# A change to a kernel

A Trainium2 kernel in Tile. Each change is traced through the code before it is run; then its result is given, and at the end why.

## The inputs

From the reference program:

~~~python
D_MODEL = 1024
BATCH = 1
SEQ = 512
DEPTH = 1
CHUNK = 64
Q_BLOCK = 128
N_MEM = 256
MIX_WIDTH = D_MODEL
FOX_WIDTH = MIX_WIDTH // 2
HGRN_WIDTH = MIX_WIDTH - FOX_WIDTH
FOX_HEAD_DIM = 64
FOX_HEADS = FOX_WIDTH // FOX_HEAD_DIM
HGRN_KEY_DIM = 128
HGRN_HEADS = HGRN_WIDTH // HGRN_KEY_DIM
HGRN_VAL_DIM = HGRN_WIDTH // HGRN_HEADS
X_HEADS = 4
X_HEAD_DIM = D_MODEL // X_HEADS
D_FF = 4 * D_MODEL
EPS = 1e-6
SPLITS = (FOX_WIDTH, FOX_WIDTH, FOX_WIDTH, FOX_HEADS, HGRN_WIDTH, HGRN_WIDTH, HGRN_WIDTH, HGRN_WIDTH)
IN_COLS = sum(SPLITS)
kernel_name = "hymba_fox_hgrn2_memory_block"
_drawn_inputs = setup_inputs
def setup_inputs(seed: int = 0) -> dict:
    key = jax.random.key(seed)
    ks = jax.random.split(key, 20)
    nrm = lambda k, shape, s: jax.random.normal(k, shape, jnp.float32) * s
    gain = lambda k, shape: 1.0 + 0.02 * jax.random.normal(k, shape, jnp.float32)
    return {
        "x": nrm(ks[0], (BATCH, SEQ, D_MODEL), 1.0),
        "mem": nrm(ks[1], (BATCH, N_MEM, D_MODEL), 1.0),
        "norm_mix_g": gain(ks[2], (DEPTH, D_MODEL)),
        "w_in": nrm(ks[3], (DEPTH, D_MODEL, IN_COLS), D_MODEL ** -0.5),
        "fox_f_bias": 1.0 + 0.1 * jax.random.normal(ks[4], (DEPTH, FOX_HEADS), jnp.float32),
        "hgrn_lb_logits": nrm(ks[5], (DEPTH + 1, HGRN_WIDTH), 0.1),
        "hgrn_norm_g": gain(ks[6], (DEPTH, HGRN_VAL_DIM)),
        "w_out": nrm(ks[7], (DEPTH, MIX_WIDTH, D_MODEL), MIX_WIDTH ** -0.5),
        "norm_x_g": gain(ks[8], (DEPTH, D_MODEL)),
        "norm_mem_g": gain(ks[9], (DEPTH, D_MODEL)),
        "w_xq": nrm(ks[10], (DEPTH, D_MODEL, D_MODEL), D_MODEL ** -0.5),
        "w_xkv": nrm(ks[11], (DEPTH, D_MODEL, 2 * D_MODEL), D_MODEL ** -0.5),
        "w_xo": nrm(ks[12], (DEPTH, D_MODEL, D_MODEL), D_MODEL ** -0.5),
        "norm_ff_g": gain(ks[13], (DEPTH, D_MODEL)),
        "w1": nrm(ks[14], (DEPTH, D_MODEL, D_FF), D_MODEL ** -0.5),
        "w2": nrm(ks[15], (DEPTH, D_FF, D_MODEL), D_FF ** -0.5),
        "final_norm_g": gain(ks[16], (D_MODEL,)),
    }
def setup_inputs(seed=0):
    import zlib
    import numpy as np
    out = dict(_drawn_inputs(seed))
    spreads = {}
    factors = {'norm_mix_g': 3.644,
     'fox_f_bias': 2.781,
     'hgrn_lb_logits': 8.0,
     'hgrn_norm_g': 6.769,
     'norm_x_g': 8.0,
     'norm_mem_g': 8.0,
     'norm_ff_g': 11.574,
     'final_norm_g': 8.212}
    for name, (base, spread) in spreads.items():
        noise = np.random.default_rng([zlib.crc32(name.encode()), seed]).standard_normal(out[name].shape)
        drawn = base * np.exp(spread * noise) if base else spread * noise
        out[name] = __import__('jax').numpy.asarray(drawn.astype(out[name].dtype))
    for name, factor in factors.items():
        out[name] = (out[name] * factor).astype(out[name].dtype)
    return out
~~~

## The kernel

This version passes the check below.

~~~python
from collections import deque
from contextlib import ExitStack
import concourse.bass as bass
import concourse.tile as tile
from concourse import mybir
from concourse._compat import with_exitstack
from concourse.masks import make_identity
F32 = mybir.dt.float32
R = mybir.dt.float32r
U8 = mybir.dt.uint8
AF = mybir.ActivationFunctionType
ALU = mybir.AluOpType
AX = mybir.AxisListType
P = 128
S = 512
NT = S // P
D = 1024
KC = D // P
M = 256
WT = 256
FH = 8
FD = 64
DFF = 4096
HG = 512
EPS = 1e-6
H1, H2, B0 = 1.6, 1.6, 3.0
GF = 5
WARM = 7
A1, A2 = 1.4, 1.2
X1, X2, X3, X4 = 1.5, 2.5, 1.5, 2.0
NEG = -3.0e38
@with_exitstack
def emit(
    ctx: ExitStack,
    tc: tile.TileContext,
    x: bass.AP,
    mem: bass.AP,
    norm_mix_g: bass.AP,
    w_in: bass.AP,
    fox_f_bias: bass.AP,
    hgrn_lb_logits: bass.AP,
    hgrn_norm_g: bass.AP,
    w_out: bass.AP,
    norm_x_g: bass.AP,
    norm_mem_g: bass.AP,
    w_xq: bass.AP,
    w_xkv: bass.AP,
    w_xo: bass.AP,
    norm_ff_g: bass.AP,
    w1: bass.AP,
    w2: bass.AP,
    final_norm_g: bass.AP,
    out: bass.AP,
):
    nc = tc.nc
    te, ve, ac, gp = nc.tensor, nc.vector, nc.scalar, nc.gpsimd
    x, mem, w_in, w_out = x[0], mem[0], w_in[0], w_out[0]
    w_xq, w_xkv, w_xo, w1, w2 = w_xq[0], w_xkv[0], w_xo[0], w1[0], w2[0]
    out = out[0]
    cp = ctx.enter_context(tc.tile_pool(name="cp", bufs=1))
    wrp = ctx.enter_context(tc.tile_pool(name="wrp", bufs=2))
    whp = ctx.enter_context(tc.tile_pool(name="whp", bufs=2))
    wlp = ctx.enter_context(tc.tile_pool(name="wlp", bufs=2))
    ap_ = ctx.enter_context(tc.tile_pool(name="ap", bufs=4))
    s4p = ctx.enter_context(tc.tile_pool(name="s4p", bufs=12))
    k4p = ctx.enter_context(tc.tile_pool(name="k4p", bufs=4))
    q2p = ctx.enter_context(tc.tile_pool(name="q2p", bufs=4))
    t3p = ctx.enter_context(tc.tile_pool(name="t3p", bufs=2))
    t2p = ctx.enter_context(tc.tile_pool(name="t2p", bufs=10))
    s3p = ctx.enter_context(tc.tile_pool(name="s3p", bufs=4))
    smp = ctx.enter_context(tc.tile_pool(name="smp", bufs=24))
    drp = ctx.enter_context(tc.tile_pool(name="drp", bufs=1, space=bass.MemoryType.DRAM))
    mmp = ctx.enter_context(tc.tile_pool(name="mmp", bufs=3, space=bass.MemoryType.PSUM))
    pvp = ctx.enter_context(tc.tile_pool(name="pvp", bufs=1, space=bass.MemoryType.PSUM))
    scp = ctx.enter_context(tc.tile_pool(name="scp", bufs=2, space=bass.MemoryType.PSUM))
    trp = ctx.enter_context(tc.tile_pool(name="trp", bufs=2, space=bass.MemoryType.PSUM))
    def act_tile(name):
        return ap_.tile([P, KC, S], R, tag="act", name=name)
    def s4(shape, name, dt=F32):
        return s4p.tile([P] + shape, dt, tag="s4", name=name)
    def k4(shape, name, dt=F32):
        return k4p.tile([P] + shape, dt, tag="k4", name=name)
    def q2(name):
        return q2p.tile([P, S], R, tag="q2", name=name)
    def t3(name):
        return t3p.tile([P, S], F32, tag="t3", name=name)
    def t2(name, dt=F32, shape=(S,)):
        return t2p.tile([P] + list(shape), dt, tag="t2", name=name)
    def sm(n, name):
        if n > 8:
            return s3p.tile([P, n], F32, tag="s3", name=name, padded_shape=[P, 32])
        return smp.tile([P, n], F32, tag="sm", name=name, padded_shape=[P, 8])
    def mm(name, shape=(S,)):
        return mmp.tile([P] + list(shape), F32, tag="mm", name=name)
    def pvt(name):
        return pvp.tile([P, S], F32, tag="pv", name=name)
    def sc(name, shape=(S,)):
        return scp.tile([P] + list(shape), F32, tag="sc", name=name)
    def tr(name, shape=(S,)):
        return trp.tile([P] + list(shape), F32, tag="tr", name=name)
    def f(a):
        return a.bitcast(F32)
    def panel(w, n0):
        return [(slice(0, WT), w[:, n0 : n0 + WT].rearrange("(k p) n -> p k n", p=P))]
    specs = []
    for n0 in (2056, 2312, 1544, 1800, 2568, 2824, 3080, 3336):
        specs.append(panel(w_in, n0))
    specs[4].append((slice(WT, WT + FH), w_in[:, 1536:1544].rearrange("(k p) n -> p k n", p=P)))
    for p in range(4):
        specs.append(
            [
                (slice(0, P), w_in[:, p * P : (p + 1) * P].rearrange("(k p) n -> p k n", p=P)),
                (slice(P, 2 * P), w_in[:, 512 + p * P : 512 + (p + 1) * P].rearrange("(k p) n -> p k n", p=P)),
            ]
        )
        if p % 2 == 0:
            specs.append(panel(w_in, 1024 + p // 2 * WT))
    for j in range(4):
        specs.append(panel(w_xkv, D + j * WT))
    for j in range(4):
        specs.append(panel(w_xkv, j * WT))
    for w in (w_out, w_xq, w_xo):
        for j in range(4):
            specs.append(panel(w, j * WT))
    NG = DFF // HG
    def up_panel(g, j):
        specs.append(panel(w1, g * HG + j * WT))
    def down_panels(g):
        for j in range(2):
            specs.append([(None, w2[g * HG : (g + 1) * HG, j * S : (j + 1) * S].rearrange("(k p) n -> p k n", p=P))])
    up_panel(0, 0)
    for g in range(NG):
        if g < NG - 1:
            up_panel(g, 1)
            up_panel(g + 1, 0)
        if g == NG - 2:
            up_panel(NG - 1, 1)
        down_panels(g)
    stream = []
    state = {"used": 0}
    def load_next(parts=2, between=None):
        i = len(stream)
        if i >= len(specs):
            return []
        spec = specs[i]
        wide = spec[0][0] is None
        nw = max(sl.stop for sl, _ in spec) if not wide else S
        shape = [P, 4, S] if wide else [P, KC, nw]
        pad = [P, 4, S + 2 * FH] if wide else [P, KC, WT + FH]
        hi = whp.tile(shape, R, tag="wh", name=f"wh{i}", padded_shape=pad)
        lo = wlp.tile(shape, R, tag="wl", name=f"wl{i}", padded_shape=pad)
        stream.append((hi, lo))
        nh, nk = shape[1] // 2, shape[1] // parts
        raws = []
        def part(q):
            ks = slice(q * nk, (q + 1) * nk)
            if q * nk % nh == 0:
                raws.append(wrp.tile([P, nh, shape[2]], F32, tag="wr", name=f"wr{i}{q}", padded_shape=[P, nh, pad[2]]))
            raw = raws[-1][:, q * nk % nh : q * nk % nh + nk, :]
            for sl, src in spec:
                nc.sync.dma_start(raw if wide else raw[:, :, sl], src[:, ks, :])
            if between is not None:
                between(q)
            def split():
                ac.activation(hi[:, ks, :], raw, AF.Copy)
                ve.tensor_tensor(lo[:, ks, :], raw, f(hi[:, ks, :]), ALU.subtract)
            return split
        return [part(q) for q in range(parts)]
    def next_panel():
        while len(stream) < min(state["used"] + 2, len(specs)):
            for split in load_next():
                split()
        r = stream[state["used"]]
        state["used"] += 1
        return r
    def chunk(t, k, sl):
        if isinstance(t, list):
            n = KC // len(t)
            return t[k // n][:, k % n, sl]
        return t[:, k, sl]
    def gemm_fm(ps, wt, col, ahi, alo, n=S, order=range(KC)):
        whi, wlo = wt
        sl = slice(col, col + P)
        for n_, k in enumerate(order):
            hi, lo = chunk(ahi, k, slice(0, n)), chunk(alo, k, slice(0, n))
            te.matmul(ps, whi[:, k, sl], hi, start=n_ == 0, stop=False)
            te.matmul(ps, whi[:, k, sl], lo, start=False, stop=False)
            te.matmul(ps, wlo[:, k, sl], hi, start=False, stop=n_ == KC - 1)
            yield 3 * n / 2400
    def gemm_tm(ps, wt, ahi, alo, tb, nk=KC):
        whi, wlo = wt
        sl = slice(tb * P, (tb + 1) * P)
        for k in range(nk):
            hi, lo = chunk(ahi, k, sl), chunk(alo, k, sl)
            te.matmul(ps, hi, whi[:, k, :], start=k == 0, stop=False)
            te.matmul(ps, hi, wlo[:, k, :], start=False, stop=False)
            te.matmul(ps, lo, whi[:, k, :], start=False, stop=k == nk - 1)
            yield 3 * whi.shape[2] / 2400
    class Fill:
        def __init__(self):
            self.q = deque()
            self.credit = 0.0
        def add(self, gen, name=None):
            self.q.append((gen, name))
        def step(self):
            gen, _ = self.q[0]
            try:
                return next(gen)
            except StopIteration:
                self.q.popleft()
                return 0.0
        def run(self, us):
            self.credit += us
            while self.credit > 0 and self.q:
                self.credit -= self.step()
            if not self.q:
                self.credit = 0.0
        def until(self, name):
            while any(n == name for _, n in self.q):
                self.credit -= self.step()
            self.credit = max(self.credit, 0.0)
    def zipped(a, b):
        for n, c in enumerate(a):
            yield c
            if n % 2 == 1:
                yield next(b, 0.0)
        yield from b
    def fill_rest(fl):
        while fl.q:
            yield fl.step()
    fill = Fill()
    def run_now(gen):
        for _ in gen:
            pass
    ctx.enter_context(tc.manual_schedule(engines={mybir.EngineType.PE}))
    ident = cp.tile([P, P], F32, name="ident")
    make_identity(nc, ident)
    xt = ap_.tile([P, NT, D], F32, tag="act", name="xt")
    gmr = t2("gmr", F32, (P,))[0:KC, :]
    ac.dma_start(gmr, norm_mix_g[0].rearrange("(k p) -> k p", p=P))
    def load_x(g):
        gs = slice(g * WT, (g + 1) * WT)
        nc.sync.dma_start(xt[:, :, gs], x[:, gs].rearrange("(t p) n -> p t n", p=P))
    load_x(0)
    first = load_next(4, lambda q: load_x(q + 1) if q < 3 else None)
    rows = t2("rows", F32, (P,))[0:33, :]
    for r, src in ((0, norm_x_g), (8, norm_mem_g), (16, norm_ff_g)):
        nc.sync.dma_start(rows[r : r + 8, :], src[0].rearrange("(k p) -> k p", p=P))
    nc.sync.dma_start(rows[24:25, :], hgrn_norm_g)
    nc.sync.dma_start(rows[25:33, :], hgrn_lb_logits.rearrange("r (k p) -> (r k) p", p=P))
    mhalf = cp.tile([P, 8], F32, name="mhalf")
    ve.memset(mhalf, -0.5)
    ones = cp.tile([P, 1], F32, name="ones")
    ve.memset(ones, 1.0)
    def rstd_of(ms, n, name, r=None):
        e = sm(n, name + "e")
        gp.tensor_scalar(e, ms, 1.0, EPS, op0=ALU.mult, op1=ALU.add)
        if r is None:
            r = sm(n, name)
        gp.tensor_tensor(r, e, mhalf[:, 0:n], op=ALU.pow)
        return r
    def norm_rows(t, name):
        ms = sm(2, name + "m")
        for i in range(2):
            junk = t2(f"{name}j{i}")
            ac.activation(junk, t[:, i * S : (i + 1) * S], AF.Square, scale=1.0 / 32.0, accum_out=ms[:, i : i + 1])
        ve.tensor_tensor(ms[:, 0:1], ms[:, 0:1], ms[:, 1:2], ALU.add)
        r = rstd_of(ms[:, 0:1], 1, name + "r")
        ve.tensor_scalar(t, t, r, None, op0=ALU.mult)
    def norm_T(src, g, hi, lo, n, name, also=None, cs=range(KC)):
        for c in cs:
            ps = tr(f"{name}t{c}", (n,))
            for tb in range(n // P):
                te.transpose(ps[:, tb * P : (tb + 1) * P], src(tb, c), ident)
            hc, lc = chunk(hi, c, slice(0, n)), chunk(lo, c, slice(0, n))
            ac.activation(hc, ps, AF.Identity, scale=g[:, c : c + 1])
            ve.scalar_tensor_tensor(lc, ps, g[:, c : c + 1], f(hc), op0=ALU.mult, op1=ALU.subtract)
            if also is not None:
                also(c, ps)
    mlev = (1, 2, 4, 8, 16, 32, 64)
    mku = cp.tile([P, 2, 7, 64], U8, name="mku")
    for half in range(2):
        mkf = t2(f"mkf{half}", F32, (7, 64))
        gp.memset(mkf, 1.0)
        for li, m in enumerate(mlev):
            v = mkf[:, li, :].rearrange("p (b m) -> p b m", m=m)
            nb = 64 // m
            o = half * m
            gp.affine_select(out=v, in_=v, compare_op=ALU.is_ge, fill=0.0, base=-o, pattern=[[-2 * m, nb], [0, m]], channel_multiplier=1)
            gp.affine_select(out=v, in_=v, compare_op=ALU.is_ge, fill=0.0, base=o + m - 1, pattern=[[2 * m, nb], [0, m]], channel_multiplier=-1)
        gp.tensor_copy(mku[:, half], mkf)
    tri = cp.tile([P, 2, P], F32, name="tri")
    gp.memset(tri, 1.0)
    gp.affine_select(out=tri[:, 0, :], in_=tri[:, 0, :], compare_op=ALU.is_ge, fill=0.0, base=0, pattern=[[1, P]], channel_multiplier=-1)
    hn_hi, hn_lo = act_tile("hn_hi"), act_tile("hn_lo")
    fb = cp.tile([P, FH], F32, name="fb")
    gp.dma_start(fb, fox_f_bias[0].partition_broadcast(P))
    xTd = drp.tile([4, P, 2, S], F32, name="xTd")
    park = {}
    ms0 = sm(NT, "ms0")
    xps = {}
    def x_T(c):
        xps[c] = (tr, sc, pvt)[(0, 0, 1, 1, 2, 0, 0, 1)[c]](f"xn{c}")
        for tb in range(NT):
            te.transpose(xps[c][:, tb * P : (tb + 1) * P], xt[:, tb, c * P : (c + 1) * P], ident)
    def x_hi(c):
        ac.activation(hn_hi[:, c, :], xps[c], AF.Identity, scale=g_mix[:, c : c + 1])
    def x_lo(c):
        ve.scalar_tensor_tensor(hn_lo[:, c, :], xps[c], g_mix[:, c : c + 1], f(hn_hi[:, c, :]), op0=ALU.mult, op1=ALU.subtract)
    def x_park(c):
        part, new_ = c // 2, c // 2 not in park
        if new_:
            park[part] = s4([2, S], f"xT{part}")
        dst = park[part][:, c % 2, :]
        if c % 2 == 0:
            ac.activation(dst, xps[c], AF.Copy)
        else:
            ve.tensor_copy(dst, xps[c])
        if not new_:
            gp.dma_start(xTd[part], park[part])
    def x_sq(tb):
        junk = s4([D], f"x0j{tb}")
        if tb < 2:
            ac.activation(junk, xt[:, tb, :], AF.Square, scale=1.0 / 32.0, accum_out=ms0[:, tb : tb + 1])
        else:
            ve.tensor_tensor_reduce(out=junk, in0=xt[:, tb, :], in1=xt[:, tb, :], scale=1.0 / D, scalar=0.0, op0=ALU.mult, op1=ALU.add, accum_out=ms0[:, tb : tb + 1])
    if WARM:
        zero = t2("zero", mybir.dt.bfloat16)
        ve.memset(zero, 0.0)
        wps = pvt("warm")
        for _ in range(WARM):
            te.matmul(wps, zero[:, 0:P], zero, start=True, stop=True)
    gmp = pvt("gmp")[:, 0:KC]
    te.transpose(gmp, gmr, ident[0:KC, 0:KC])
    g_mix = cp.tile([P, KC], F32, name="g_mix")
    with tc.manual_schedule(engines={mybir.EngineType.Activation, mybir.EngineType.DVE}):
        ve.tensor_copy(g_mix, gmp)
        x_T(0)
        x_T(1)
        first[0]()
        x_hi(0)
        x_lo(0)
        x_hi(1)
        x_lo(1)
        wt0 = stream[0]
        state["used"] = 1
        gfps = [mm(f"gf{i}") for i in range(2)]
        gfg = [gemm_fm(gfps[i], wt0, i * P, hn_hi, hn_lo) for i in range(2)]
        second = []
        jobs = (
            (first[1],),
            (lambda: x_park(0), lambda: x_park(1), first[2]),
            (first[3], lambda: second.extend(load_next())),
            (lambda: x_sq(0), lambda: x_park(3)),
            (lambda: x_sq(1),),
            (lambda: x_sq(2), lambda: second[0]()),
            (lambda: x_sq(3), lambda: second[1]()),
            (lambda: x_park(2),),
        )
        for c in range(KC):
            for g in gfg:
                next(g)
            if c + 2 < KC:
                x_T(c + 2)
                x_hi(c + 2)
                x_lo(c + 2)
            for job in jobs[c]:
                job()
        for g in gfg:
            assert next(g, None) is None
        gps = sc("gps", (33,))
        te.transpose(gps, rows, ident[0:33, 0:33])
        gv = cp.tile([P, 33], F32, name="gv")
        ve.tensor_copy(gv, gps)
        lmx = sm(4, "lmx")
        ve.tensor_tensor(lmx, gv[:, 25:29], gv[:, 29:33], ALU.max)
        le = cp.tile([P, 2, 4], F32, name="le")
        ve.tensor_tensor(le, gv[:, 25:33].rearrange("p (r k) -> p r k", r=2), lmx.unsqueeze(1).to_broadcast([P, 2, 4]), ALU.subtract)
        ac.activation(le, le, AF.Exp)
        lden = sm(4, "lden")
        lb = cp.tile([P, 4], F32, name="lb")
        oml = cp.tile([P, 4], F32, name="oml")
        wt1 = stream[1]
        state["used"] = 2
        third = load_next()
        gfps.append(mm("gf2"))
        gf2 = gemm_fm(gfps[2], wt1, 0, hn_hi, hn_lo)
        for _ in range(GF):
            next(gf2)
        ve.tensor_tensor(lden, le[:, 0, :], le[:, 1, :], ALU.add)
        ve.reciprocal(lden, lden)
        ve.tensor_tensor(lb, le[:, 0, :], lden, ALU.mult)
        ve.tensor_scalar(oml, lb, -1.0, 1.0, op0=ALU.mult, op1=ALU.add)
        x_park(4)
        x_park(5)
        x_park(6)
        x_park(7)
        third[0]()
        r0 = cp.tile([P, NT], F32, name="r0")
        rstd_of(ms0, NT, "r0", r0)
        pb = sc("rbc")
        for tb in range(NT):
            te.matmul(pb[:, tb * P : (tb + 1) * P], r0[:, tb : tb + 1].to_broadcast([P, P]), ident, start=True, stop=True)
        rbc = cp.tile([P, S], F32, name="rbc")
        ve.tensor_copy(rbc, pb)
        run_now(gf2)
        third[1]()
    g_x, g_mem, g_ff, g_h = gv[:, 0:8], gv[:, 8:16], gv[:, 16:24], gv[:, 24:25]
    Fg, Mv, Sa, Ag = [], [], [], []
    for hp in range(2):
        Fg.append(s4([2, S], f"F{hp}"))
        Mv.append(s4([2, S], f"mov{hp}"))
        Sa.append(s4([2, S], f"sta{hp}"))
    def kt_(h):
        return (Sa, Mv)[h % 2][h // 2][:, h % 2, :]
    def qt_(h):
        return (Mv, Sa)[h % 2][h // 2][:, h % 2, :]
    for hp in range(2):
        for j in range(2):
            h = 2 * hp + j
            if h == 3:
                gfps.append(mm("gf3"))
                run_now(gemm_fm(gfps[3], wt1, P, hn_hi, hn_lo))
            ps = gfps[h]
            sg = t2(f"sg{h}")
            ve.tensor_tensor(sg, ps, rbc, ALU.mult)
            ac.activation(sg, sg, AF.Sigmoid)
            ac.activation(Fg[hp][:, j, :], sg, AF.Identity, scale=oml[:, h : h + 1], bias=lb[:, h : h + 1])
            ac.activation(kt_(h), Fg[hp][:, j, :], AF.Identity, scale=-1.0, bias=1.0)
    for hp in range(2):
        wt = next_panel()
        for j in range(2):
            h = 2 * hp + j
            ps = mm(f"gq{h}")
            run_now(gemm_fm(ps, wt, j * P, hn_hi, hn_lo))
            ve.tensor_tensor(qt_(h), ps, rbc, ALU.mult)
            ac.activation(qt_(h), qt_(h), AF.Silu)
    def proj_tm(dst, n0, func, name):
        wt = next_panel()
        for tp in range(2):
            ps = mm(f"{name}{n0}{tp}", (2, WT))
            for j in range(2):
                yield from gemm_tm(ps[:, j, :], wt, hn_hi, hn_lo, 2 * tp + j)
            for j in range(2):
                tb = 2 * tp + j
                ac.activation(dst[tp][:, j, n0 : n0 + WT], ps[:, j, :], func, scale=r0[:, tb : tb + 1])
    iv = [s4([2, S], f"iv{t}") for t in range(2)]
    gg = []
    fvt = []
    z = sm(32, "z")
    z3 = z.rearrange("p (t h) -> p t h", h=FH)
    def proj_if():
        wt = next_panel()
        for tb in range(NT):
            ps = mm(f"gi0{tb}", (WT + FH,))
            yield from gemm_tm(ps, wt, hn_hi, hn_lo, tb)
            ac.activation(iv[tb // 2][:, tb % 2, 0:WT], ps[:, 0:WT], AF.Identity, scale=r0[:, tb : tb + 1])
            ve.scalar_tensor_tensor(z3[:, tb, :], ps[:, WT : WT + FH], r0[:, tb : tb + 1], fb, op0=ALU.mult, op1=ALU.add)
    def new(lst, name):
        lst.extend((k4 if name == "gg" else s4)([2, S], f"{name}{t}") for t in range(2))
        return
        yield
    fill.add(proj_if(), "ff")
    fill.add(proj_tm(iv, WT, AF.Identity, "gi"))
    fill.add(new(gg, "gg"))
    for n0 in (0, WT):
        fill.add(proj_tm(gg, n0, AF.Silu, "gg"), f"gg{n0}")
    for hp in range(2):
        A_ = s4([8, P], f"A{hp}")
        Ag.append(A_)
        for j in range(2):
            h = 2 * hp + j
            ps = sc(f"dg{h}", (4, P))
            for c in range(NT):
                cs = slice(c * P, (c + 1) * P)
                te.matmul(ps[:, c, :], kt_(h)[:, cs], qt_(h)[:, cs], start=True, stop=True)
            ve.tensor_tensor(A_[:, 4 * j : 4 * j + 4, :], ps, ident.unsqueeze(1).to_broadcast([P, 4, P]), ALU.mult)
            gp.tensor_tensor(qt_(h), qt_(h), Fg[hp][:, j, :], op=ALU.mult)
            fill.run(1.6)
    Ft = cp.tile([P, NT, FH], F32, name="Ft")
    Fd = drp.tile([FH, S], F32, name="Fd")
    pre, lf = sm(32, "pre"), sm(32, "lf")
    def gates():
        za = sm(32, "za")
        ac.activation(za, z, AF.Abs)
        ac.activation(za, za, AF.Exp, scale=-1.0)
        ac.activation(za, za, AF.Ln, bias=1.0)
        ve.scalar_tensor_tensor(lf, z, 0.0, za, op0=ALU.min, op1=ALU.subtract)
        ve.tensor_copy(pre[:, 0:8], lf[:, 0:8])
        for tb in range(1, NT - 1):
            b8 = slice(tb * FH, (tb + 1) * FH)
            ve.tensor_tensor(pre[:, b8], pre[:, (tb - 1) * FH : tb * FH], lf[:, b8], ALU.add)
    def gate_sums():
        pF = tr("pF", (32,))
        te.matmul(pF, tri[:, 0, :], lf, start=True, stop=False)
        te.matmul(pF[:, FH:32], tri[:, 1, :], pre[:, 0:24], start=False, stop=True)
        ve.tensor_copy(Ft, pF.rearrange("p (t h) -> p t h", h=FH))
    def gate_rows():
        pFr = tr("pFr")
        for tb in range(NT):
            te.transpose(pFr[0:FH, tb * P : (tb + 1) * P], Ft[:, tb, :], ident)
        Fr = t2("Fr")
        ve.tensor_copy(Fr[0:FH, :], pFr[0:FH, :])
        gp.dma_start(Fd, Fr[0:FH, :])
    def halves(a, m):
        return a.rearrange("p (b two m) -> p b two m", two=2, m=m)
    for li, m in enumerate(mlev):
        nb = 64 // m
        if li == 3:
            fill.until("ff")
            gates()
        if li == 5:
            gate_sums()
        if li == 6:
            gate_rows()
        for hp in range(2):
            F_, M_, S_, A_ = Fg[hp], Mv[hp], Sa[hp], Ag[hp]
            mix = t2(f"mix{hp}{m}", F32, (NT, P))
            mv_ = halves(mix.rearrange("p c t -> p (c t)"), m)
            ac.activation(mv_[:, :, 0, :], halves(kt_(2 * hp), m)[:, :, 0, :], AF.Copy)
            ac.activation(mv_[:, :, 1, :], halves(qt_(2 * hp + 1), m)[:, :, 1, :], AF.Copy)
            ps = sc(f"lv{hp}{m}", (NT, 2, 64))
            for c in range(NT):
                rhs = bass.AP(M_.tensor, M_.offset + c * P + m, [list(M_.ap[0]), [S - m, 2], [2 * m, nb], [1, m]])
                te.matmul(ps[:, c].rearrange("p u (b m) -> p u b m", m=m), mix[:, c, :], rhs, start=True, stop=True)
            for j in range(2):
                ve.copy_predicated(
                    A_[:, 4 * j : 4 * j + 4].rearrange("p c (b two m) -> p c b two m", two=2, m=m)[:, :, :, 1 - j, :],
                    mku[:, j, li, :].rearrange("p (b m) -> p b m", m=m).unsqueeze(1).to_broadcast([P, NT, nb, m]),
                    ps[:, :, j, :].rearrange("p c (b m) -> p c b m", m=m),
                )
            for j in range(2):
                h = 2 * hp + j
                qv, kv, fv = halves(qt_(h), m), halves(kt_(h), m), halves(F_[:, j, :], m)
                bshape = [P, S // (2 * m), m]
                ve.tensor_tensor(qv[:, :, 1, :], qv[:, :, 1, :], fv[:, :, 0, 0:1].to_broadcast(bshape), ALU.mult)
                (ve, gp)[j].tensor_tensor(kv[:, :, 0, :], kv[:, :, 0, :], fv[:, :, 1, 0:1].to_broadcast(bshape), op=ALU.mult)
            fv = halves(F_.rearrange("p h t -> p (h t)"), m)
            gp.tensor_tensor(fv[:, :, 0, 0:1], fv[:, :, 0, 0:1], fv[:, :, 1, 0:1], op=ALU.mult)
            fill.run(2.7)
    fq, fk, fF = {}, {}, {}
    def fox_proj(p):
        wt = next_panel()
        fq[p] = [q2(f"q{p}{j}") for j in range(2)]
        ps = mm(f"pq{p}")
        yield from gemm_fm(ps, wt, 0, hn_hi, hn_lo)
        t = t3(f"qs{p}")
        ve.scalar_tensor_tensor(t, ps, 0.125, rbc, op0=ALU.mult, op1=ALU.mult)
        for j in range(2):
            r, r2 = slice(64 * j, 64 * j + 64), slice(64 - 64 * j, 128 - 64 * j)
            ac.activation(fq[p][j][r, :], t[r, :], AF.Copy)
            ve.tensor_tensor(fq[p][j][r2, :], t[r, :], f(fq[p][j][r, :]), ALU.subtract)
        kh, kl = k4([2, S], f"kh{p}", R), k4([2, S], f"kl{p}", R)
        fk[p] = (kh, kl)
        for j in range(2):
            gp.memset(f(kl[64 - 64 * j : 128 - 64 * j, j, :]), 0.0)
        ps = mm(f"pk{p}")
        yield from gemm_fm(ps, wt, P, hn_hi, hn_lo)
        t = t3(f"ks{p}")
        ve.tensor_tensor(t, ps, rbc, ALU.mult)
        for j in range(2):
            r, r2 = slice(64 * j, 64 * j + 64), slice(64 - 64 * j, 128 - 64 * j)
            ac.activation(kh[r, j, :], t[r, :], AF.Copy)
            ac.activation(kh[r2, j, :], t[r, :], AF.Copy)
            ve.tensor_tensor(kl[r, j, :], t[r, :], f(kh[r, j, :]), ALU.subtract)
    fill.add(fox_proj(0), "proj0")
    fill.until("gg256")
    fill.run(1.0)
    for hp in range(2):
        pa = tr(f"pa{hp}", (NT, P))
        for c in range(NT):
            te.transpose(pa[:, c, :], Ag[hp][:, 4 + c, :], ident)
        ac.activation(Ag[hp][:, 4:8, :], pa, AF.Copy)
        fill.run(1.0)
    mt = []
    for t in range(2):
        m_ = s4([D], f"mt{t}")
        gp.dma_start(m_, mem[t * P : (t + 1) * P, :])
        norm_rows(m_, f"m{t}")
        mt.append(m_)
    mx_hi, mx_lo = act_tile("mx_hi"), act_tile("mx_lo")
    St = None
    pending = None
    def to_mix(c, rec):
        cs = slice(c * P, (c + 1) * P)
        pr = tr(f"pr{c}", (4, P))
        for h in range(4):
            te.transpose(pr[:, h, :], rec[:, h, :], ident)
        ac.activation(mx_hi[:, 4:8, cs], pr, AF.Identity, scale=g_h)
        ve.scalar_tensor_tensor(mx_lo[:, 4:8, cs], pr, g_h, f(mx_hi[:, 4:8, cs]), op0=ALU.mult, op1=ALU.subtract)
    for c in range(NT):
        cs = slice(c * P, (c + 1) * P)
        it = iv[c // 2][:, c % 2, :].rearrange("p (h v) -> p h v", v=P)
        gt = gg[c // 2][:, c % 2, :].rearrange("p (h v) -> p h v", v=P)
        if c < NT - 1:
            pk = tr(f"pk{c}", (4, P))
            for h in range(4):
                te.transpose(pk[:, h, :], kt_(h)[:, cs], ident)
            kt = t2(f"kt{c}", F32, (4, P))
            ac.activation(kt, pk, AF.Copy)
        po = sc(f"po{c}", (4, P))
        for h in range(4):
            te.matmul(po[:, h, :], Ag[h // 2][:, (h % 2) * 4 + c, :], it[:, h, :], start=True, stop=c == 0)
            if c > 0:
                te.matmul(po[:, h, :], qt_(h)[:, cs], St[:, h, :], start=False, stop=True)
        hs = sm(4, f"hs{c}")
        for h in range(4):
            j = t2(f"hj{c}{h}", F32, (P,))
            ac.activation(j, po[:, h, :], AF.Square, scale=128.0 ** -0.5, accum_out=hs[:, h : h + 1])
        hr = rstd_of(hs, 4, f"hr{c}")
        rec = t2(f"rec{c}", F32, (4, P))
        for h in range(4):
            ve.scalar_tensor_tensor(rec[:, h, :], po[:, h, :], hr[:, h : h + 1], gt[:, h, :], op0=ALU.mult, op1=ALU.mult)
        fill.run(H1)
        if c < NT - 1:
            pst = sc(f"pst{c}", (4, P))
            for h in range(4):
                te.matmul(pst[:, h, :], kt[:, h, :], it[:, h, :], start=True, stop=True)
            Sn = t2(f"S{c}", F32, (4, P))
            if c == 0:
                ve.tensor_copy(Sn, pst)
            else:
                for h in range(4):
                    ve.scalar_tensor_tensor(
                        Sn[:, h, :], St[:, h, :], Fg[h // 2][:, h % 2, c * P : c * P + 1], pst[:, h, :], op0=ALU.mult, op1=ALU.add
                    )
            St = Sn
        if pending is not None:
            to_mix(*pending)
        pending = (c, rec)
        fill.run(H2)
    me_hi, me_lo, xvh, xvl, kTh, kTl = [], [], [], [], [], []
    def mem_T():
        me_hi.extend(s4([4, M], f"meh{t}", R) for t in range(2))
        me_lo.extend(s4([4, M], f"mel{t}", R) for t in range(2))
        for c in range(KC):
            norm_T(lambda tb, c: mt[tb][:, c * P : (c + 1) * P], g_mem, me_hi, me_lo, M, "mn", cs=(c,))
            yield 0.25
    def mem_v(j):
        wt = next_panel()
        if j == 0:
            xvh.extend(s4([D], f"xvh{t}", R) for t in range(2))
            xvl.extend(s4([D], f"xvl{t}", R) for t in range(2))
        ps = mm(f"xv{j}", (2, WT))
        js = slice(j * WT, (j + 1) * WT)
        for t in range(2):
            yield from gemm_tm(ps[:, t, :], wt, me_hi, me_lo, t)
        for t in range(2):
            ac.activation(xvh[t][:, js], ps[:, t, :], AF.Copy)
            ve.tensor_tensor(xvl[t][:, js], ps[:, t, :], f(xvh[t][:, js]), ALU.subtract)
    def mem_k(j):
        wt = next_panel()
        kT = k4([2, 2, M], f"kT{j}", R)
        ps = mm(f"xk{j}", (2, M))
        for i in range(2):
            yield from gemm_fm(ps[:, i, :], wt, i * P, me_hi, me_lo, M)
        ac.activation(kT[:, 0], ps, AF.Copy)
        ve.tensor_tensor(kT[:, 1], ps, f(kT[:, 0]), ALU.subtract)
        kTh.append(kT[:, 0])
        kTl.append(kT[:, 1])
    units = [(p, tb, j) for p in range(4) for tb in range(NT) for j in range(2)]
    prob, probT, fpv = {}, {}, {}
    def fox_bias(u):
        p, tb, j = u
        h, n = 2 * p + j, (tb + 1) * P
        if tb == 0:
            fF[h] = t2(f"nF{h}")
            gp.dma_start(fF[h], Fd[h, :].partition_broadcast(P))
        bi = t2(f"bi{h}{tb}")
        prob[u] = bi
        ts_ = slice(tb * P, n)
        gp.tensor_scalar(bi[:, 0:n], fF[h][:, 0:n], -1.0, Ft[:, tb, h : h + 1], op0=ALU.mult, op1=ALU.add)
        gp.affine_select(out=bi[:, ts_], in_=bi[:, ts_], compare_op=ALU.is_ge, fill=NEG, base=0, pattern=[[-1, P]], channel_multiplier=1)
    def fox_scores(u):
        p, tb, j = u
        h, n = 2 * p + j, (tb + 1) * P
        ts_ = slice(tb * P, n)
        kh, kl = fk[p]
        ps = sc(f"ps{h}{tb}")
        te.matmul(ps[:, 0:n], fq[p][j][:, ts_], kh[:, j, 0:n], start=True, stop=False)
        te.matmul(ps[:, 0:n], fq[p][j][:, ts_], kl[:, j, 0:n], start=False, stop=True)
        b = prob[u][:, 0:n]
        mx = sm(1, f"mx{h}{tb}")
        ve.tensor_tensor_reduce(out=b, in0=ps[:, 0:n], in1=b, scale=-1.0, scalar=-NEG, op0=ALU.add, op1=ALU.min, accum_out=mx)
        den = sm(1, f"dn{h}{tb}")
        ac.activation(b, b, AF.Exp, bias=mx, scale=-1.0, accum_out=den)
        ve.reciprocal(den, den)
        ve.tensor_scalar(b, b, den, None, op0=ALU.mult)
    def fox_T(u):
        p, tb, j = u
        h, n = 2 * p + j, (tb + 1) * P
        pt = tr(f"pt{h}{tb}")
        for sb in range(tb + 1):
            ss = slice(sb * P, (sb + 1) * P)
            te.transpose(pt[:, ss], prob[u][:, ss], ident)
        probT[u] = t2(f"pts{h}{tb}")
        if j == 0:
            ac.activation(probT[u][:, 0:n], pt[:, 0:n], AF.Copy)
        else:
            ve.tensor_copy(probT[u][:, 0:n], pt[:, 0:n])
    def fox_out(p, tb):
        if tb == 0:
            fpv[p] = pvt(f"pv{p}")
        pv = fpv[p]
        ts_ = slice(tb * P, (tb + 1) * P)
        for sb in range(tb + 1):
            for j in range(2):
                h = 2 * p + j
                te.matmul(
                    pv[64 * j : 64 * j + 64, ts_],
                    fvt[sb // 2][:, sb % 2, h * FD : (h + 1) * FD],
                    probT[p, tb, j][:, sb * P : (sb + 1) * P],
                    start=sb == 0,
                    stop=sb == tb,
                )
        if tb == NT - 1:
            ac.activation(mx_hi[:, p, :], pv, AF.Copy)
            ve.tensor_tensor(mx_lo[:, p, :], pv, f(mx_hi[:, p, :]), ALU.subtract)
    fill.until("proj0")
    fvt.extend(s4([2, S], f"fv{t}") for t in range(2))
    fill.add(proj_tm(fvt, 0, AF.Identity, "fv"), "fv0")
    fox_bias(units[0])
    fill.run(2.0)
    to_mix(*pending)
    fill.run(B0)
    for n in range(len(units) + 2):
        if n < len(units):
            p, tb, j = units[n]
            if (tb, j) == (0, 0):
                fill.until(f"proj{p}")
                if p == 0:
                    fill.add(zipped(fox_proj(1), mem_T()), "proj1")
                elif p == 1:
                    fill.add(fox_proj(2), "proj2")
                    fill.add(proj_tm(fvt, WT, AF.Identity, "fv"), "fv256")
                elif p == 2:
                    fill.until("fv256")
                    fill.add(fox_proj(3), "proj3")
                    for i in range(4):
                        fill.add(mem_v(i))
                    for i in range(4):
                        fill.add(mem_k(i))
            if n == 2:
                fill.until("fv0")
            if n + 1 < len(units):
                fox_bias(units[n + 1])
            fox_scores(units[n])
        fill.run(A1)
        if n >= 2 and units[n - 2][2] == 1:
            fox_out(*units[n - 2][0:2])
        fill.run(A2)
        if 1 <= n <= len(units):
            fox_T(units[n - 1])
    hT = []
    def load_hT():
        for j in range(4):
            t = s4([2, S], f"hT{j}")
            gp.dma_start(t, xTd[j])
            hT.append(t)
    def hTc(c):
        return hT[c // 2][:, c % 2, :]
    run_now(fill_rest(fill))
    load_hT()
    def residual(src_hi, src_lo, g, dst_hi, dst_lo, name, ssq, order, nlast, after=None):
        ps_, gens = {}, {}
        def open_(c):
            if c % 2 == 0:
                open_.wt = next_panel()
            ps_[c] = mm(f"{name}{c}")
            gens[c] = gemm_fm(ps_[c], open_.wt, (c % 2) * P, src_hi, src_lo, order=order)
        def early():
            for c in range(3):
                open_(c)
                for _ in range(KC - nlast):
                    yield next(gens[c])
        def rest():
            for c in range(KC):
                if c not in gens:
                    open_(c)
                yield from gens[c]
                hc = hTc(c)
                ve.tensor_tensor(hc, hc, ps_[c], ALU.add)
                ac.activation(dst_hi[:, c, :], hc, AF.Identity, scale=g[:, c : c + 1])
                ve.scalar_tensor_tensor(dst_lo[:, c, :], hc, g[:, c : c + 1], f(dst_hi[:, c, :]), op0=ALU.mult, op1=ALU.subtract)
                if c == 0:
                    gp.tensor_tensor(ssq, hc, hc, op=ALU.mult)
                else:
                    sq = t2(f"{name}sq{c}")
                    gp.tensor_tensor(sq, hc, hc, op=ALU.mult)
                    gp.tensor_tensor(ssq, ssq, sq, op=ALU.add)
                if after is not None and c > 0:
                    after(c - 1)
        return early, rest
    def mean_sq(ssq, name):
        pm = tr(name, (NT,))
        for tb in range(NT):
            te.matmul(pm[:, tb : tb + 1], ssq[:, tb * P : (tb + 1) * P], ones, start=True, stop=True)
        ms = sm(NT, name + "m")
        ve.tensor_scalar(ms, pm, 1.0 / D, None, op0=ALU.mult)
        return ms
    x1_hi, x1_lo = act_tile("x1_hi"), act_tile("x1_lo")
    ssq1 = t2("ssq1")
    _, wo_rest = residual(mx_hi, mx_lo, g_x, x1_hi, x1_lo, "wo", ssq1, (4, 5, 6, 7, 0, 1, 2, 3), 1)
    run_now(wo_rest())
    o_hi, o_lo = act_tile("o_hi"), act_tile("o_lo")
    x2 = []
    xq, xps, xpr, xpT = {}, {}, {}, {}
    def x_proj(h):
        wt = next_panel()
        xq[h] = []
        for i in range(2):
            ps = mm(f"xq{h}{i}")
            yield from gemm_fm(ps, wt, i * P, x1_hi, x1_lo)
            a, b = q2(f"xqh{h}{i}"), q2(f"xql{h}{i}")
            ac.activation(a, ps, AF.Copy)
            ve.tensor_tensor(b, ps, f(a), ALU.subtract)
            xq[h].append((a, b))
    run_now(x_proj(0))
    ms1 = mean_sq(ssq1, "pm1")
    r1 = rstd_of(ms1, NT, "r1")
    r16 = cp.tile([P, NT], F32, name="r16")
    gp.tensor_scalar(r16, r1, 1.0 / 16.0, 0.0, op0=ALU.mult, op1=ALU.add)
    def x_scores(h, tp):
        ps = sc(f"xs{h}{tp}", (2, M))
        for j in range(2):
            ts_ = slice((2 * tp + j) * P, (2 * tp + j + 1) * P)
            for i in range(2):
                a, b = xq[h][i]
                kh_, kl_ = kTh[h][:, i, :], kTl[h][:, i, :]
                te.matmul(ps[:, j, :], a[:, ts_], kh_, start=i == 0, stop=False)
                te.matmul(ps[:, j, :], a[:, ts_], kl_, start=False, stop=False)
                te.matmul(ps[:, j, :], b[:, ts_], kh_, start=False, stop=i == 1)
        mx = sm(2, f"xm{h}{tp}")
        ve.tensor_reduce(mx, ps, AX.X, ALU.max)
        nm = sm(2, f"xn{h}{tp}")
        ve.scalar_tensor_tensor(nm, mx, -1.0, r16[:, 2 * tp : 2 * tp + 2], op0=ALU.mult, op1=ALU.mult)
        den = sm(2, f"xd{h}{tp}")
        pr_ = t2(f"xp{h}{tp}", F32, (2, M))
        for j in range(2):
            tb = 2 * tp + j
            ac.activation(pr_[:, j, :], ps[:, j, :], AF.Exp, bias=nm[:, j : j + 1], scale=r16[:, tb : tb + 1], accum_out=den[:, j : j + 1])
        ve.reciprocal(den, den)
        for j in range(2):
            ve.tensor_scalar(pr_[:, j, :], pr_[:, j, :], den[:, j : j + 1], None, op0=ALU.mult)
        xpr[h, tp] = pr_
    def x_T_(h, tp):
        if tp == 0:
            xpT[h] = [tr(f"xpt{h}{mc}") for mc in range(2)]
        for j in range(2):
            tb = 2 * tp + j
            for mc in range(2):
                te.transpose(xpT[h][mc][:, tb * P : (tb + 1) * P], xpr[h, tp][:, j, mc * P : (mc + 1) * P], ident)
    def x_out(h, pth, ptl):
        for vb in range(2):
            c = 2 * h + vb
            vs = slice(c * P, (c + 1) * P)
            ps = pvt(f"xo{c}") if vb == 0 else sc(f"xo{c}")
            for mc in range(2):
                te.matmul(ps, xvh[mc][:, vs], pth[:, mc, :], start=mc == 0, stop=False)
                te.matmul(ps, xvh[mc][:, vs], ptl[:, mc, :], start=False, stop=False)
                te.matmul(ps, xvl[mc][:, vs], pth[:, mc, :], start=False, stop=mc == 1)
            ac.activation(o_hi[:, c, :], ps, AF.Copy)
            ve.tensor_tensor(o_lo[:, c, :], ps, f(o_hi[:, c, :]), ALU.subtract)
    acc = []
    def to_tok(c):
        ps = tr(f"ht{c}")
        for tb in range(NT):
            te.transpose(ps[:, tb * P : (tb + 1) * P], hTc(c)[:, tb * P : (tb + 1) * P], ident)
        for tb in range(NT):
            d, s_ = acc[tb][:, c * P : (c + 1) * P], ps[:, tb * P : (tb + 1) * P]
            if tb % 2 == 0:
                ac.activation(d, s_, AF.Copy)
            else:
                ve.tensor_copy(d, s_)
    fill.add(x_proj(1), "xq1")
    fill.run(2.0)
    for h in range(4):
        if 0 < h < 3:
            fill.add(x_proj(h + 1), f"xq{h + 1}")
        elif h == 3:
            x2_hi, x2_lo = act_tile("x2_hi"), act_tile("x2_lo")
            ssq2 = t2("ssq2")
            early, rest = residual(o_hi, o_lo, g_ff, x2_hi, x2_lo, "xw", ssq2, range(KC), 2, to_tok)
            fill.add(early())
        x_scores(h, 0)
        fill.run(X1)
        x_scores(h, 1)
        fill.run(X2)
        x_T_(h, 0)
        fill.run(X3)
        x_T_(h, 1)
        pth, ptl = s4([2, S], f"pth{h}", R), s4([2, S], f"ptl{h}", R)
        for mc in range(2):
            ac.activation(pth[:, mc, :], xpT[h][mc], AF.Copy)
            ve.tensor_tensor(ptl[:, mc, :], xpT[h][mc], f(pth[:, mc, :]), ALU.subtract)
        if h < 3:
            fill.until(f"xq{h + 1}")
        else:
            fill.run(X4)
        x_out(h, pth, ptl)
    run_now(fill_rest(fill))
    acc.extend(s4([D], f"acc{tb}") for tb in range(NT))
    run_now(rest())
    gfin = k4([D], "gfin")
    gp.dma_start(gfin, final_norm_g.partition_broadcast(P))
    hid = {}
    def mlp_up(g, jp):
        wt = next_panel()
        for i in range(2):
            ps = mm(f"u{g}{jp}{i}")
            run_now(gemm_fm(ps, wt, i * P, x2_hi, x2_lo))
            if (g, jp, i) == (0, 0, 0):
                to_tok(KC - 1)
            u = t2(f"ur{g}{jp}{i}")
            ac.activation(u, ps, AF.Relu)
            sq = t2(f"us{g}{jp}{i}")
            ve.tensor_tensor(sq, u, u, ALU.mult)
            hb = s4([2, S], f"hb{g}{jp}{i}", R)
            ac.activation(hb[:, 0, :], sq, AF.Copy)
            ve.tensor_tensor(hb[:, 1, :], sq, f(hb[:, 0, :]), ALU.subtract)
            hid[g, 2 * jp + i] = hb
    def mlp_down(g, wt, half, tb):
        whi, wlo = wt
        ts_ = slice(tb * P, (tb + 1) * P)
        ps = mm(f"y{g}{half}{tb}")
        for k in range(4):
            hb = hid[g, k]
            te.matmul(ps, hb[:, 0, ts_], whi[:, k, :], start=k == 0, stop=False)
            te.matmul(ps, hb[:, 0, ts_], wlo[:, k, :], start=False, stop=False)
            te.matmul(ps, hb[:, 1, ts_], whi[:, k, :], start=False, stop=k == 3)
        a = acc[tb][:, half * S : (half + 1) * S]
        ve.scalar_tensor_tensor(a, ps, rs2[:, tb : tb + 1], a, op0=ALU.mult, op1=ALU.add)
    def final_norm(tb):
        o = k4([2, S], f"fo{tb}")
        a = acc[tb].rearrange("p (h n) -> p h n", h=2)
        ms = sm(2, f"fm{tb}")
        for half in range(2):
            ac.activation(o[:, half, :], a[:, half, :], AF.Square, scale=1.0 / 32.0, accum_out=ms[:, half : half + 1])
        e = sm(1, f"fe{tb}")
        gp.tensor_tensor(e, ms[:, 0:1], ms[:, 1:2], op=ALU.add)
        r = rstd_of(e, 1, f"fr{tb}")
        for half in range(2):
            hs_ = slice(half * S, (half + 1) * S)
            ve.scalar_tensor_tensor(o[:, half, :], a[:, half, :], r, gfin[:, hs_], op0=ALU.mult, op1=ALU.mult)
            (nc.sync, ac)[half].dma_start(out[tb * P : (tb + 1) * P, hs_], o[:, half, :])
    mlp_up(0, 0)
    ms2 = mean_sq(ssq2, "pm2")
    rs2 = cp.tile([P, NT], F32, name="rs2")
    ve.tensor_scalar(rs2, ms2, EPS, None, op0=ALU.add)
    ve.reciprocal(rs2, rs2)
    for g in range(NG):
        if g < NG - 1:
            mlp_up(g, 1)
            mlp_up(g + 1, 0)
        if g == NG - 2:
            mlp_up(NG - 1, 1)
        if g < NG - 1:
            for half in range(2):
                wt = next_panel()
                for tb in range(NT):
                    mlp_down(g, wt, half, tb)
        else:
            wts = [next_panel(), next_panel()]
            for tb in range(NT):
                for half in range(2):
                    mlp_down(g, wts[half], half, tb)
                final_norm(tb)
_INS = ['x', 'mem', 'norm_mix_g', 'w_in', 'fox_f_bias', 'hgrn_lb_logits', 'hgrn_norm_g', 'w_out', 'norm_x_g', 'norm_mem_g', 'w_xq', 'w_xkv', 'w_xo', 'norm_ff_g', 'w1', 'w2', 'final_norm_g']
_OUTS = [((1, 512, 1024), 'float32')]
def kernel(**inputs):
    import numpy as _np
    import concourse.bacc as _bacc
    import concourse.tile as _tile
    from concourse import mybir as _mybir
    from concourse.bass_utils import run_bass_kernel_spmd as _run
    nc = _bacc.Bacc("TRN2", target_bir_lowering=False, num_devices=1)
    arrays, args = {}, []
    for name in _INS:
        a = _np.ascontiguousarray(inputs[name])
        arrays[f"in_{name}_dram"] = a
        args.append(nc.dram_tensor(f"in_{name}_dram", a.shape, _mybir.dt.from_np(a.dtype), kind="ExternalInput").ap())
    for i, (shape, dtype) in enumerate(_OUTS):
        dt = _mybir.dt.from_np(_np.dtype(dtype))
        args.append(nc.dram_tensor(f"out_{i}_dram", shape, dt, kind="ExternalOutput").ap())
    with _tile.TileContext(nc) as tc:
        emit(tc, *args)
    r = _run(nc, [arrays], core_ids=[0])
    got = tuple(r.results[0][f"out_{i}_dram"] for i in range(len(_OUTS)))
    return got[0]
~~~

## The check

Each version is built for the chip and then run in the instruction-level simulator with its race detector on. The run must end, and the outputs must be finite and agree with the reference within bounds. A version can fail by a data race, a semaphore race, a deadlock, NaN or inf, wrong values, a read of memory that it has not written, or a refusal by the build. The simulator fills memory that was never written with NaN and refuses most reads of bytes that still belong to an earlier tile. Tile gives a tile its slot at its first write; tiles of one tag take their slots in the order in which the code first writes them, while other ready work may be reordered; a deadlock over slots is found when the kernel is built.

## Change 1, to the kernel above

~~~diff
--- before.py
+++ after.py
@@ -298,6 +298,10 @@
     xTd = drp.tile([4, P, 2, S], F32, name="xTd")
     park = {}
     ms0 = sm(NT, "ms0")
+    gv = cp.tile([P, 33], F32, name="gv")
+    lmx, lden = sm(4, "lmx"), sm(4, "lden")
+    le = cp.tile([P, 2, 4], F32, name="le")
+    lb, oml = cp.tile([P, 4], F32, name="lb"), cp.tile([P, 4], F32, name="oml")
     xps = {}
     def x_T(c):
         xps[c] = (tr, sc, pvt)[(0, 0, 1, 1, 2, 0, 0, 1)[c]](f"xn{c}")
@@ -347,39 +351,43 @@
         gfps = [mm(f"gf{i}") for i in range(2)]
         gfg = [gemm_fm(gfps[i], wt0, i * P, hn_hi, hn_lo) for i in range(2)]
         second = []
+        def l_soft():
+            gps = sc("gps", (33,))
+            te.transpose(gps, rows, ident[0:33, 0:33])
+            ve.tensor_copy(gv, gps)
+            ve.tensor_tensor(lmx, gv[:, 25:29], gv[:, 29:33], ALU.max)
+            ve.tensor_tensor(le, gv[:, 25:33].rearrange("p (r k) -> p r k", r=2), lmx.unsqueeze(1).to_broadcast([P, 2, 4]), ALU.subtract)
+            ac.activation(le, le, AF.Exp)
+            ve.tensor_tensor(lden, le[:, 0, :], le[:, 1, :], ALU.add)
+            ve.reciprocal(lden, lden)
+            ve.tensor_tensor(lb, le[:, 0, :], lden, ALU.mult)
+            ve.tensor_scalar(oml, lb, -1.0, 1.0, op0=ALU.mult, op1=ALU.add)
         jobs = (
             (first[1],),
             (lambda: x_park(0), lambda: x_park(1), first[2]),
             (first[3], lambda: second.extend(load_next())),
             (lambda: x_sq(0), lambda: x_park(3)),
-            (lambda: x_sq(1),),
-            (lambda: x_sq(2), lambda: second[0]()),
+            (lambda: x_sq(1), lambda: x_sq(2)),
+            (lambda: second[0](),),
             (lambda: x_sq(3), lambda: second[1]()),
-            (lambda: x_park(2),),
+            (lambda: l_soft(),),
         )
         for c in range(KC):
             for g in gfg:
                 next(g)
             if c + 2 < KC:
                 x_T(c + 2)
+            for job in jobs[c][0:1] if c == 4 else ():
+                job()
+            if c + 2 < KC:
                 x_hi(c + 2)
                 x_lo(c + 2)
-            for job in jobs[c]:
+            for job in jobs[c][1:] if c == 4 else jobs[c]:
                 job()
         for g in gfg:
             assert next(g, None) is None
-        gps = sc("gps", (33,))
-        te.transpose(gps, rows, ident[0:33, 0:33])
-        gv = cp.tile([P, 33], F32, name="gv")
-        ve.tensor_copy(gv, gps)
-        lmx = sm(4, "lmx")
-        ve.tensor_tensor(lmx, gv[:, 25:29], gv[:, 29:33], ALU.max)
-        le = cp.tile([P, 2, 4], F32, name="le")
-        ve.tensor_tensor(le, gv[:, 25:33].rearrange("p (r k) -> p r k", r=2), lmx.unsqueeze(1).to_broadcast([P, 2, 4]), ALU.subtract)
-        ac.activation(le, le, AF.Exp)
-        lden = sm(4, "lden")
-        lb = cp.tile([P, 4], F32, name="lb")
-        oml = cp.tile([P, 4], F32, name="oml")
+        x_park(2)
+        x_park(7)
         wt1 = stream[1]
         state["used"] = 2
         third = load_next()
@@ -387,15 +395,6 @@
         gf2 = gemm_fm(gfps[2], wt1, 0, hn_hi, hn_lo)
         for _ in range(GF):
             next(gf2)
-        ve.tensor_tensor(lden, le[:, 0, :], le[:, 1, :], ALU.add)
-        ve.reciprocal(lden, lden)
-        ve.tensor_tensor(lb, le[:, 0, :], lden, ALU.mult)
-        ve.tensor_scalar(oml, lb, -1.0, 1.0, op0=ALU.mult, op1=ALU.add)
-        x_park(4)
-        x_park(5)
-        x_park(6)
-        x_park(7)
-        third[0]()
         r0 = cp.tile([P, NT], F32, name="r0")
         rstd_of(ms0, NT, "r0", r0)
         pb = sc("rbc")
@@ -404,29 +403,39 @@
         rbc = cp.tile([P, S], F32, name="rbc")
         ve.tensor_copy(rbc, pb)
         run_now(gf2)
+        gfps.append(mm("gf3"))
+        gf3 = gemm_fm(gfps[3], wt1, P, hn_hi, hn_lo)
+        Fg, Mv, Sa, Ag = [], [], [], []
+        for hp in range(2):
+            Fg.append(s4([2, S], f"F{hp}"))
+            Mv.append(s4([2, S], f"mov{hp}"))
+            Sa.append(s4([2, S], f"sta{hp}"))
+        def kt_(h):
+            return (Sa, Mv)[h % 2][h // 2][:, h % 2, :]
+        def qt_(h):
+            return (Mv, Sa)[h % 2][h // 2][:, h % 2, :]
+        sg = [t2(f"sg{h}") for h in range(4)]
+        def gate(h):
+            ve.tensor_tensor(sg[h], gfps[h], rbc, ALU.mult)
+            ac.activation(sg[h], sg[h], AF.Sigmoid)
+        def forget(h):
+            F_ = Fg[h // 2][:, h % 2, :]
+            ac.activation(F_, sg[h], AF.Identity, scale=oml[:, h : h + 1], bias=lb[:, h : h + 1])
+            ac.activation(kt_(h), F_, AF.Identity, scale=-1.0, bias=1.0)
+        x_park(4)
+        x_park(6)
+        gate(0)
+        gate(1)
+        x_park(5)
+        third[0]()
         third[1]()
+        run_now(gf3)
+        gate(2)
+        for h in range(3):
+            forget(h)
     g_x, g_mem, g_ff, g_h = gv[:, 0:8], gv[:, 8:16], gv[:, 16:24], gv[:, 24:25]
-    Fg, Mv, Sa, Ag = [], [], [], []
-    for hp in range(2):
-        Fg.append(s4([2, S], f"F{hp}"))
-        Mv.append(s4([2, S], f"mov{hp}"))
-        Sa.append(s4([2, S], f"sta{hp}"))
-    def kt_(h):
-        return (Sa, Mv)[h % 2][h // 2][:, h % 2, :]
-    def qt_(h):
-        return (Mv, Sa)[h % 2][h // 2][:, h % 2, :]
-    for hp in range(2):
-        for j in range(2):
-            h = 2 * hp + j
-            if h == 3:
-                gfps.append(mm("gf3"))
-                run_now(gemm_fm(gfps[3], wt1, P, hn_hi, hn_lo))
-            ps = gfps[h]
-            sg = t2(f"sg{h}")
-            ve.tensor_tensor(sg, ps, rbc, ALU.mult)
-            ac.activation(sg, sg, AF.Sigmoid)
-            ac.activation(Fg[hp][:, j, :], sg, AF.Identity, scale=oml[:, h : h + 1], bias=lb[:, h : h + 1])
-            ac.activation(kt_(h), Fg[hp][:, j, :], AF.Identity, scale=-1.0, bias=1.0)
+    gate(3)
+    forget(3)
     for hp in range(2):
         wt = next_panel()
         for j in range(2):
~~~

### Trace

**Step 1. Inventory, in diff order.**
- Hunk 1: `gv`, `lmx`, `lden`, `le`, `lb`, `oml` are created before the x_T machinery (pool `cp`, tag `sm`). Shapes are unchanged.
- Hunk 2a: `l_soft()` gathers the `gps` transpose (PSUM tag `sc`), the copy to `gv`, max, subtract, Exp, sum, reciprocal, `lb` and `oml`.
- Hunk 2b: `jobs[4]` gets `x_sq(1)` and `x_sq(2)`; `jobs[5]` keeps `second[0]`; `jobs[7]` swaps `x_park(2)` for `l_soft`.
- Hunk 2c: at c == 4, `x_sq(1)` runs between `x_T(6)` and `x_hi(6)`.
- Hunk 2d: `x_park(2)` and `x_park(7)` run after the loop.
- Hunk 3: the `lb`/`oml` arithmetic, parks 4 to 7 and `third[0]()` leave their old place.
- Hunk 4: `gf3`, `Fg/Mv/Sa`, `sg`, `gate` and `forget` move inside the manual block, with parks 4, 6, 5 and both `third` splits. Tags touched include `mm`, `s4`, `t2`, `wh`, `wl`.

**Step 2. New operands and names.** `gv`, `lmx`, `le`, `lden`, `lb` and `oml` are written in `l_soft` before each is read: `ve.tensor_copy(gv, gps)`, then max, subtract, Exp, sum, reciprocal, `lb`, `oml`. A slot is given at first write, so creating them early takes nothing early. Each engine operand is the same as before; `gps` is read by DVE, which may read PSUM. `forget` reads `oml`/`lb` after `l_soft` in the code. `kt_`, `qt_`, `Fg`, `Mv`, `Sa`, `Ag` are set inside a `with` block of the same function, so later code sees them. Nothing is unwritten here.

**Step 3. PSUM slots during the loop.** The table `(tr, sc, pvt)[(0, 0, 1, 1, 2, 0, 0, 1)[c]]` gives xn0 and xn1 to `tr`, xn2 and xn3 to `sc`, xn4 to `pv`, xn5 and xn6 to `tr`, xn7 to `sc`. Pool sizes are `tr` 2, `sc` 2, `pv` 1, `mm` 3. A slot becomes free after every accessor of its tile, which means x_hi, x_lo and x_park.
- Before the loop: xn0, xn1 fill `tr`.
- c = 0: `x_T(2)` takes one `sc` slot.
- c = 1: `x_T(3)` takes the other `sc` slot; parks 0 and 1 release both `tr` slots.
- c = 2: `x_T(4)` takes `pv`, after `gmp` was read by the `g_mix` copy.
- c = 3: `x_T(5)` takes a `tr` slot. `x_park(3)` in `jobs[3]` releases xn3's `sc` slot.
- c = 4: `x_T(6)` takes the other `tr` slot.
- c = 5: `x_T(7)` takes the `sc` slot xn3 left. Now `sc` holds xn2 and xn7.
- c = 6: nothing is parked. `x_sq(3)` and `second[1]` touch no `sc` tile.
- c = 7: `l_soft` asks for `sc("gps", (33,))`, first written by `te.transpose(gps, rows, ...)`.

**Step 4. Is there a free `sc` slot for gps?** xn2 is still to be read by `x_park(2)`, and xn7 by `x_park(7)`. Both calls are now written after the loop, after `l_soft`. In the earlier version `jobs[7]` was `x_park(2)` itself, so its slot was released before `gps` was created. That release is what the swap removed. So the transpose of `gps` has to wait for `x_park(2)` or `x_park(7)`.

**Step 5. Can either park run ahead of l_soft?** `x_park(2)` has c % 2 == 0, so it is `ac.activation(dst, xps[c], AF.Copy)` on ACT. `x_park(7)` is `ve.tensor_copy(dst, xps[c])` on DVE. This region sits under `tc.manual_schedule(engines={mybir.EngineType.Activation, mybir.EngineType.DVE})`, inside an outer manual schedule for PE. These three engines therefore take the written order, and the Trainium skill's PSUM page states that ScalarE and VectorE queues are strict FIFO.
- ACT order: ..., `ac.activation(le, le, AF.Exp)`, then park 2. Exp reads `le`, which DVE computes from `gv`, which comes from `gps`.
- DVE order: ..., `ve.tensor_copy(gv, gps)`, ..., then park 7. The copy reads `gps`.
- PE order: the transpose into `gps` needs a slot.

The cycle by ACT is: gps transpose → slot of xn2 → park 2 → Exp in front of it → `le` → `gv` → gps transpose. The cycle by DVE is: gps transpose → slot of xn7 → park 7 → copy of `gps` in front of it → gps transpose. Both holders of the tag are behind a consumer of the very tile that needs a slot.

**Step 6. Could another slot serve?** `scp` has `bufs=2`, and PSUM is already 3 + 1 + 2 + 2 = 8 banks. `gps` uses only tag `sc`. No third slot exists, and no alternative order is open to the three manual engines.

**Step 7. The c == 4 split.** `jobs[4][0:1]` is `x_sq(1)` on ACT, with inputs `xt` and a fresh `s4` junk. `x_sq(2)` follows on DVE. `x_hi(6)` and `x_lo(6)` only run later. `x_sq(3)` stays in `jobs[6]`, so `ms0` is complete before `rstd_of(ms0, ...)`. Harmless.

**Step 8. Remaining slots, supposing the loop got through.** `pb` would need an `sc` slot; parks 2 and 7 and the reads of `gps` precede it. `gf3` is the fourth `mm` tile; `gate(0)` is written before `run_now(gf3)` and reads gf0, so a slot comes free. The park DMAs fire on the second park of each pair: park 2 for part 1, park 6 for part 3 (park 7 opened it), park 5 for part 2. `third[0]` writes `wh`/`wl` slots of panel 0, whose matmuls ended with the loop. `forget(3)` has `oml`/`lb` ready. Four live `sg` tiles fit among ten `t2` slots. No second fault appears.

**Step 9. Weighing.** The only fault is the slot cycle over tag `sc` at c = 7. It does not depend on timing, because the order on PE, ACT and DVE is fixed and both slots are held. The forecast is a deadlock, most likely found while the kernel is built, before any value is computed.

Verdict before the run: it deadlocks (chance of passing: 3 in 100).

### Result

The version deadlocked.

~~~text
DeadlockException: Deadlock detected!
Tile gps_341 (needed by I-342, InstMatmult from kernel.py::356) is waiting for a slot of tag 'sc' of pool 'scp' (bufs=2); all of that tag's slots are held by xn2_227, xn7_316.
Tile wr30_461 (needed by I-462, InstDMACopy from kernel.py::161) is waiting for a slot of tag 'wr' of pool 'wrp' (bufs=2); all of that tag's slots are held by wr20_357, wr21_359.
If the tiles on a line above must be live at the same time, raise bufs= for their tag or give some of them another tag.
  line 994, in kernel: with _tile.TileContext(nc) as tc:
~~~

## Trying a fix

Steps 3 to 5 found it: `gps_341`, needed by I-342, is refused while `xn2_227` and `xn7_316` hold both `scp` slots. The `wr30_461` line, naming `wr20_357` and `wr21_359`, follows from it: both `third` splits stand behind the blocked `l_soft`.

~~~diff
--- before.py
+++ after.py
@@ -353,5 +353,5 @@
         second = []
         def l_soft():
-            gps = sc("gps", (33,))
+            gps = mm("gps", (33,))
             te.transpose(gps, rows, ident[0:33, 0:33])
             ve.tensor_copy(gv, gps)
~~~

At c = 7 only gf0 and gf1 hold `mm` slots, so `gps` takes the third without either park. The copy to `gv` frees it for gf2; gf3 takes a slot after `gate(0)` or `gate(1)` reads. Parks 2 and 7 then run before `rbc` needs `sc`. PSUM stays at 8 banks. The new risk is a wait of gf2 on that copy, which depends on no later matmul. A hidden fault in the moved gate code remains possible. Chance of passing: 92 in 100.

The patched version passed the check.

The pass confirms that `gps` under tag `mm` ends the slot cycle; the patched version was not run on a chip. It cures the fault for the check and keeps every moved line. It gives up the idle third `mm` slot: gf2's first matmul may have to wait for the copy to `gv`. Writing `x_park(2)` ahead of `l_soft()` in the last job, as the passing kernel ordered it, is another place to mend.

## Why change 1 failed

A new tile of a tag whose slots are all held needs a release, and that release must not stand, in a fixed order, behind an instruction that needs the new tile. This comes from the slot rule stated under the check, `bufs=2` of `scp` and the manual schedule. Before the change, `x_park(2)` in the last job, ahead of the transpose into `gps`, protected these lines.

On a chip. The build stops while the instructions are being ordered, so no program exists and nothing reaches a chip.

The trace in hindsight. Steps 3 to 5 decided it: the count of `sc` holders at c = 7, and the consumers of `gps` in front of both releasing parks. Step 6 adds up the PSUM pools correctly, 3 + 1 + 2 + 2 = 8 banks; within them `mm` still had one idle slot at c = 7, which the patch uses. Step 7 puts `x_sq(2)` ahead of `x_hi(6)` and `x_lo(6)`; the code writes only `x_sq(1)` ahead of them, and `x_sq(2)` follows `x_lo(6)`, which leaves the step's conclusion standing. The trace did not forecast the `wr` line. The patched version keeps the c == 4 split, `gf3`, `sg` and all the late parks, so its pass bears out the conclusions of steps 7 and 8 as far as the check goes, though with `gps` in `mm`, `gf3` is the fifth tile of that tag and not the fourth.

To carry over. When a tile's first write moves ahead of the last uses of other tiles of its tag, count the live tiles against `bufs`. If no slot is free, check that at least one releasing use can run without waiting, through its data or through a fixed queue order, for an instruction that needs the new tile or a result computed from it.
